# A change to a kernel

A Trainium2 kernel in Tile. Each change is traced through the code before it is run; then its result is given, and at the end why.

## The inputs

From the reference program:

~~~python
D_MODEL = 1024
BATCH = 1
SEQ = 256
DEPTH = 1
N_HEADS = 8
HEAD_DIM = 128
ATTN_WIDTH = N_HEADS * HEAD_DIM
CONV_WIDTH = 1024
CONV_K = 3
MOBA_BLOCK = 256
MOBA_TOPK = 3
Q_CHUNK = 8
N_BUCKETS = 32
MAX_DISTANCE = 128
EPS = 1e-6
IN_WIDTHS = (ATTN_WIDTH, ATTN_WIDTH, ATTN_WIDTH, ATTN_WIDTH,
             CONV_WIDTH, CONV_WIDTH, CONV_WIDTH, CONV_WIDTH,
             D_MODEL, D_MODEL)
IN_COLS = sum(IN_WIDTHS)
IN_OFFSETS = tuple(int(o) for o in np.cumsum(IN_WIDTHS)[:-1])
kernel_name = "moba_shortconv_gated_hybrid_layer"
_drawn_inputs = setup_inputs
def setup_inputs(seed: int = 0) -> dict:
    key = jax.random.key(seed)
    ks = jax.random.split(key, 13)
    nrm = jax.random.normal
    f32 = jnp.float32
    return {
        "x": nrm(ks[0], (BATCH, SEQ, D_MODEL), f32),
        "c": nrm(ks[1], (BATCH, D_MODEL), f32),
        "norm_g": 1.0 + 0.05 * nrm(ks[2], (DEPTH, D_MODEL), f32),
        "w_ada": 0.5 * D_MODEL ** -0.5 * nrm(ks[3], (DEPTH, D_MODEL, 3 * D_MODEL), f32),
        "b_ada": 0.1 * nrm(ks[4], (DEPTH, 3 * D_MODEL), f32),
        "w_in": D_MODEL ** -0.5 * nrm(ks[5], (DEPTH, D_MODEL, IN_COLS), f32),
        "conv_w": CONV_K ** -0.5 * nrm(ks[6], (DEPTH, CONV_K, CONV_WIDTH), f32),
        "w_o_attn": ATTN_WIDTH ** -0.5 * nrm(ks[7], (DEPTH, ATTN_WIDTH, D_MODEL), f32),
        "w_o_conv": CONV_WIDTH ** -0.5 * nrm(ks[8], (DEPTH, CONV_WIDTH, D_MODEL), f32),
        "w_out": D_MODEL ** -0.5 * nrm(ks[9], (DEPTH, D_MODEL, D_MODEL), f32),
        "rel_bias": 0.5 * nrm(ks[10], (N_BUCKETS, N_HEADS), f32),
        "final_g": 1.0 + 0.05 * nrm(ks[11], (D_MODEL,), f32),
    }
def setup_inputs(seed=0):
    import zlib
    import numpy as np
    out = dict(_drawn_inputs(seed))
    spreads = {}
    factors = {'norm_g': 3.329, 'rel_bias': 4.818}
    for name, (base, spread) in spreads.items():
        noise = np.random.default_rng([zlib.crc32(name.encode()), seed]).standard_normal(out[name].shape)
        drawn = base * np.exp(spread * noise) if base else spread * noise
        out[name] = __import__('jax').numpy.asarray(drawn.astype(out[name].dtype))
    for name, factor in factors.items():
        out[name] = (out[name] * factor).astype(out[name].dtype)
    return out
~~~

## The kernel

This version passes the check below.

~~~python
import math
from contextlib import ExitStack
import numpy as np
import concourse.bass as bass
import concourse.tile as tile
from concourse import mybir
from concourse.masks import make_identity
from concourse._compat import with_exitstack
F32 = mybir.dt.float32
F32R = mybir.dt.float32r
AF = mybir.ActivationFunctionType
ALU = mybir.AluOpType
PSUM = bass.MemoryType.PSUM
P = 128
D = 1024
S = 256
NH = 8
KT = D // P
NT = 16
EPS = 1e-6
NEG = -1.0e30
BLK = {n: i * D for i, n in enumerate(("q", "k", "v", "ga", "cb", "cc", "cx", "gc", "ma", "mc"))}
WARM = 4
WARM2 = 6
EARLYC = 2
HALF = 8
AHEAD = 3
VCUT = 640
NATIVES = [16, 2, 0, 0, 0, 0, 0, 0]
CUTS0 = (0, 2, 3, 4)
UNITS = ([("ada", i) for i in range(KT)] + [("gate", i) for i in range(4)]
         + [("v", n, kh) for n in range(2) for kh in range(2)]
         + [(b, j) for b in ("cc", "cx", "cb", "ga", "gc", "ma", "mc", "oa", "oc") for j in range(4)]
         + [("wo", n, kh) for n in range(2) for kh in range(2)])
UNIT = {key: i for i, key in enumerate(UNITS)}
@with_exitstack
def layer_kernel(ctx: ExitStack, tc, x, c, vec, wp_all, slab_all, onehot, final_g, out):
    nc = tc.nc
    x, out = x[0], out[0]
    const = ctx.enter_context(tc.tile_pool(name="const", bufs=1))
    big = ctx.enter_context(tc.tile_pool(name="big", bufs=1))
    wp = ctx.enter_context(tc.tile_pool(name="wp", bufs=3))
    tp = ctx.enter_context(tc.tile_pool(name="tp", bufs=2))
    ps = ctx.enter_context(tc.tile_pool(name="ps", bufs=1, space=PSUM))
    RAW_BUFS = 5
    def bank(name):
        return ps.tile([P, 512], F32, tag="acc", name=name, bufs=8)
    def raw_tile(shape, name):
        return wp.tile(shape, F32, tag="raw", name=name, bufs=RAW_BUFS)
    def load(key, name):
        t = raw_tile([P, 2048], name)
        nc.sync.dma_start(t, wp_all[UNIT[key]])
        return t
    def split(raw, shape, name, n=1, pin=lambda i: i):
        hi = wp.tile(shape, F32R, tag="hi", name=name + "h")
        lo = wp.tile(shape, F32R, tag="lo", name=name + "l")
        w = shape[1] // n
        for i in range(n):
            s = slice(i * w, (i + 1) * w)
            pin(nc.scalar.activation(hi[:, s], raw[:, s], AF.Copy))
            pin(nc.vector.tensor_sub(lo[:, s], raw[:, s], hi[:, s].bitcast(F32)))
        return hi, lo
    pin = tc.keep_in_program_order
    H = big.tile([P, KT, 512], F32R, tag="H", name="H")
    QK = big.tile([P, 2 * NH, S], F32, tag="QK", name="QK")
    V = big.tile([P, 2, D], F32, tag="V", name="V")
    xx = big.tile([P, 4, D], F32, tag="GA", name="xx")
    xnT = big.tile([P, KT, S], F32, tag="BI", name="xnT")
    csb = big.tile([P, D], F32, tag="AG", name="csb")
    crow = big.tile([1, D], F32, tag="GB", name="crow")
    vecs = const.tile([56, P], F32, name="vecs")
    oneh = const.tile([32, 3 * P + NH], F32, name="oneh")
    ident = const.tile([P, P], F32, name="ident")
    ones = const.tile([P, P], F32, name="ones")
    mhalf = const.tile([P, 1], F32, name="mhalf")
    vT = const.tile([P, 56], F32, name="vT")
    rv = const.tile([NH, 3 * P], F32, name="rv")
    scs = const.tile([P, KT, 2], F32, name="scs")
    parts = const.tile([P, KT, 2, 5], F32, name="parts")
    gcol = const.tile([P, KT], F32, name="gcol")
    gpart = const.tile([P, KT, 2], F32, name="gpart")
    adas, slabs, hfs, his, los = {}, {}, {}, {}, {}
    def load_ada(i, cuts):
        adas[i] = big.tile([P, 2048], F32, tag=("AT", "YB", "V")[i % 3], name=f"ada{i}")
        for a, b in zip(cuts, cuts[1:]):
            pin(nc.sync.dma_start(adas[i][:, a * 512:b * 512], wp_all[UNIT["ada", i]][:, a * 512:b * 512]))
    def load_wide(i):
        adas[i] = big.tile([P, 2048], F32, tag=("AT", "YB", "V")[i % 3], name=f"ada{i}")
        for s in range(2):
            pin(nc.sync.dma_start(adas[i][:, s * D:(s + 1) * D], wp_all[UNIT["ada", i]][:, s * D:(s + 1) * D]))
    def load_slab(i, h):
        if h == 0:
            slabs[i] = raw_tile([P, NT * P], f"slab{i}")
        cols = slice(HALF * P, NT * P) if h else slice(0, HALF * P)
        pin(nc.sync.dma_start(slabs[i][:, cols], slab_all[i * P:(i + 1) * P, cols]))
    def load_ktile(i):
        load_slab(i, 0)
        if i + 1 < KT:
            load_wide(i + 1)
        load_slab(i, 1)
    pin(nc.sync.dma_start(crow, c))
    pin(nc.sync.dma_start(xx[:, 0, :], x[0:P, :]))
    pin(nc.sync.dma_start(xx[:, 1, :], x[P:2 * P, :]))
    load_ada(0, CUTS0)
    for h in range(2):
        load_slab(0, h)
    load_wide(1)
    for i in range(1, AHEAD):
        load_ktile(i)
    nc.vector.memset(ones, 1.0)
    nc.vector.memset(mhalf, -0.5)
    nc.vector.memset(parts[:, :, :, 2:4], 0.0)
    make_identity(nc, ident)
    nc.gpsimd.dma_start(vecs, vec)
    nc.gpsimd.dma_start(oneh, onehot)
    nc.gpsimd.memset(rv[:, 0:127], NEG)
    warmup = const.tile([P, 1], F32, name="warmup")
    pin(nc.scalar.activation(warmup, mhalf, AF.Sigmoid))
    wt = bank("wt")
    def warm(n):
        for _ in range(n):
            pin(nc.tensor.matmul(wt[:, 0:P], ones, ones, start=True, stop=True))
    def rms_scale(ss, name):
        ms = tp.tile([P, 1], F32, tag="ms", name=name + "m")
        pin(nc.vector.tensor_scalar(ms, ss, 1.0 / D, EPS, op0=ALU.mult, op1=ALU.add))
        r = tp.tile([P, 1], F32, tag="rs", name=name + "r")
        nc.gpsimd.tensor_tensor(r, ms, mhalf, op=ALU.pow)
        return r
    def ada_dot(i, cuts, n):
        for a, b in zip(cuts, cuts[1:]):
            w = (b - a) * 256
            for s in range(2):
                for q in range(0, w, n):
                    k = a * 256 + q
                    src = adas[i][:, a * 512 + s * w + q:a * 512 + s * w + q + n]
                    pin(nc.vector.tensor_tensor_reduce(src, src, csb[:, k:k + n], vT[:, i:i + 1] if s else 1.0, 0.0,
                                                       ALU.mult, ALU.add, parts[:, i, s, k // n:k // n + 1]))
                    yield
        pin(nc.vector.reduce_sum(scs[:, i, :], parts[:, i], axis=mybir.AxisListType.X))
    def wide_dot(i):
        for s in range(2):
            src = adas[i][:, s * D:(s + 1) * D]
            pin(nc.vector.tensor_tensor_reduce(src, src, csb, vT[:, i:i + 1] if s else 1.0, modb[:, i, s:s + 1],
                                               ALU.mult, ALU.add, scs[:, i, s:s + 1]))
    def run(gen, n=9):
        for _ in range(n):
            next(gen, None)
    def modulated(i, dst):
        pin(nc.scalar.activation(dst, xnT[:, i, :], AF.Identity, scale=scs[:, i, 1:2], bias=scs[:, i, 0:1]))
    def full_h(i):
        hfs[i] = tp.tile([P, S], F32, tag="low", name=f"hf{i}", bufs=4)
        modulated(i, hfs[i])
    def high_h(i):
        modulated(i, H[:, i, 0:S])
    def low_h(i):
        pin(nc.vector.tensor_sub(H[:, i, S:2 * S], hfs[i], H[:, i, 0:S].bitcast(F32)))
    def span(i, h):
        m = NT - NATIVES[i]
        return range(0, min(HALF, m)) if h == 0 else range(HALF, m)
    def split_slab(i, h):
        if h == 0:
            his[i] = wp.tile([P, NT * P], F32R, tag="hi", name=f"slab{i}h")
            los[i] = wp.tile([P, NT * P], F32R, tag="lo", name=f"slab{i}l")
        js = span(i, h)
        cols = slice(js[0] * P, (js[-1] + 1) * P)
        pin(nc.scalar.activation(his[i][:, cols], slabs[i][:, cols], AF.Copy))
    def low_slab(i, h, n=1):
        js = span(i, h)
        w = len(js) * P // n
        for c0 in range(js[0] * P, (js[-1] + 1) * P, w):
            cols = slice(c0, c0 + w)
            pin(nc.vector.tensor_sub(los[i][:, cols], slabs[i][:, cols], his[i][:, cols].bitcast(F32)))
    def passes(i, acc):
        a, b = span(i, 0), span(i, 1)
        nat = range(NT - NATIVES[i], NT)
        hh, hl = H[:, i, 0:S], H[:, i, S:2 * S]
        opened = set()
        order = ((his, hh, a, 0), (los, hh, a, 0), (his, hl, a, 1), (slabs, hfs[i], nat, 1), (his, hh, b, 0),
                 (his, hl, b, 0), (los, hh, b, 1))
        for w, x, js, last in order:
            for j in js:
                pin(nc.tensor.matmul(acc[j // 2][:, (j % 2) * S:(j % 2 + 1) * S], w[i][:, j * P:(j + 1) * P], x,
                                     start=(i == 0 and j // 2 not in opened), stop=(i == KT - 1 and last == 1),
                                     skip_group_check=True))
                opened.add(j // 2)
    def xn_trans(t, k):
        c0 = (k % 2) * S + t * P
        pin(nc.tensor.transpose(px[k // 2][:, c0:c0 + P], xx[:, 2 + t, k * P:(k + 1) * P], ident))
    def xn_copy(g):
        dst = xnT[:, 2 * g:2 * g + 2, :].rearrange("p a b -> p (a b)")
        if g % 2 == 0:
            pin(nc.scalar.activation(dst, px[g], AF.Copy))
        else:
            pin(nc.vector.tensor_copy(dst, px[g]))
    ss = tp.tile([P, 2], F32, name="ss")
    warm(WARM)
    pc = [bank(f"pc{n}") for n in range(2)]
    for n in range(2):
        pin(nc.tensor.matmul(pc[n], ones[0:1, :], crow[:, n * 512:(n + 1) * 512], start=True, stop=True))
    pv = bank("pv")
    pin(nc.tensor.transpose(pv[:, 0:56], vecs, ident[0:56, 0:56]))
    px = [bank(f"px{g}") for g in range(4)]
    warm(WARM2)
    def silu_part(n):
        cols = slice(n * 512, (n + 1) * 512)
        pin(nc.scalar.activation(csb[:, cols], pc[n], AF.Sigmoid))
        pin(nc.vector.tensor_mul(csb[:, cols], csb[:, cols], pc[n]))
    def square(t):
        pin(nc.scalar.activation(xx[:, 2 + t, :], xx[:, t, :], AF.Square, accum_out=ss[:, t:t + 1]))
    silu_part(0)
    square(0)
    r0 = rms_scale(ss[:, 0:1], "r0")
    pin(nc.vector.tensor_copy(vT, pv[:, 0:56]))
    modb = vT[:, 8:24].rearrange("p (k s) -> p k s", s=2)
    pin(nc.vector.scalar_tensor_tensor(modb[:, :, 1], modb[:, :, 1], 1.0, vT[:, 0:KT], op0=ALU.add, op1=ALU.mult))
    pin(nc.vector.tensor_copy(parts[:, :, :, 4], modb))
    silu_part(1)
    square(1)
    dot = ada_dot(0, CUTS0, 256)
    run(dot, EARLYC)
    r1 = rms_scale(ss[:, 1:2], "r1")
    run(dot)
    pin(nc.scalar.activation(xx[:, 2, :], xx[:, 0, :], AF.Copy, scale=r0))
    for k in range(2):
        xn_trans(0, k)
    pin(nc.scalar.activation(xx[:, 3, 0:256], xx[:, 1, 0:256], AF.Copy, scale=r1))
    for k in range(2):
        xn_trans(1, k)
    pin(nc.scalar.activation(xx[:, 3, 256:], xx[:, 1, 256:], AF.Copy, scale=r1))
    xn_copy(0)
    for k in range(2, KT):
        xn_trans(0, k)
    for k in range(2, KT):
        xn_trans(1, k)
    pb = wt[0:NH, P:512]
    pin(nc.tensor.matmul(pb, oneh[:, 3 * P:], oneh[:, 0:3 * P], start=True, stop=True))
    full_h(0)
    xn_copy(1)
    xn_copy(3)
    xn_copy(2)
    pin(nc.scalar.activation(H[:, 0, 0:S], hfs[0], AF.Copy))
    low_h(0)
    pin(nc.scalar.activation(rv[:, 127:], pb[:, 127:], AF.Copy))
    rvd = tc.dram_tile([NH, 3 * P], F32, name="rvd")
    nc.gpsimd.dma_start(rvd, rv)
    acc = [bank(f"acc{j}") for j in range(NT // 2)]
    for i in range(KT):
        if i + AHEAD < KT:
            load_ktile(i + AHEAD)
        if i:
            split_slab(i, 1)
        if i + 1 < KT:
            wide_dot(i + 1)
        if i:
            low_slab(i, 1)
        passes(i, acc)
        if i + 2 < KT:
            split_slab(i + 1, 0)
            high_h(i + 1)
            full_h(i + 1)
            low_slab(i + 1, 0)
            low_h(i + 1)
        elif i + 1 < KT:
            high_h(i + 1)
            split_slab(i + 1, 0)
            full_h(i + 1)
            low_slab(i + 1, 0, 2)
            low_h(i + 1)
    def evac(j, on_vector):
        dst, src = QK[:, 2 * j:2 * j + 2, :], acc[j].rearrange("p (a b) -> p a b", a=2)
        scale = float(P) ** -0.5 if 2 * j < NH else 1.0
        if not on_vector:
            pin(nc.scalar.activation(dst, src, AF.Copy, scale=scale))
        elif 2 * j < NH:
            pin(nc.vector.tensor_scalar_mul(dst, src, scale))
        else:
            pin(nc.vector.tensor_copy(dst, src))
    def vsplit(kh):
        raw = load(("v", 0, kh), f"wv0{kh}").rearrange("p (k n) -> p k n", k=4)
        return split(raw, [P, 4, 512], f"v0{kh}", 2, pin)
    v0 = []
    for j in range(NT // 2):
        if j < 2:
            evac(j, j == 0)
            v0.append(vsplit(j))
        else:
            evac(j, j % 2 == 1)
    BI = big.tile([P, NH, 256], F32, tag="BI", name="BI")
    nc.scalar.dma_start(BI, bass.AP(tensor=rvd.tensor, offset=rvd.offset, ap=[[1, P], [3 * P, NH], [1, 256]]))
    def fold(a, dst, name):
        low = tp.tile([P, S], F32, tag="low", name="low" + name, bufs=4)
        nc.scalar.activation(low, a[:, S:], AF.Copy)
        nc.vector.tensor_add(dst, a[:, 0:S], low)
    def tmp(tag, name, bufs=2):
        return tp.tile([P, 2, S], F32, tag=tag, name=name, bufs=bufs)
    def unit(key, rhs, dst):
        name = f"{key[0]}{key[1]}"
        raw = load(key, "w" + name).rearrange("p (k n) -> p k n", k=KT)
        hi, lo = split(raw, [P, KT, 256], name)
        for t in range(2):
            a = bank(f"a{name}{t}")
            cols = slice(t * P, (t + 1) * P)
            for k in range(KT):
                nc.tensor.matmul(a, hi[:, k, cols], rhs[:, k, :], start=(k == 0), stop=False)
                nc.tensor.matmul(a[:, S:], lo[:, k, cols], rhs[:, k, 0:S], start=False, stop=(k == KT - 1))
            fold(a, dst[:, t, :], f"{name}{t}")
        return dst
    def put(src, dst, j, pin=lambda i: i):
        pin(nc.scalar.activation(dst[:, 2 * j:2 * j + 2, 0:S], src, AF.Copy))
        pin(nc.vector.tensor_sub(dst[:, 2 * j:2 * j + 2, S:], src, dst[:, 2 * j:2 * j + 2, 0:S].bitcast(F32)))
    def rows_mm(a, xs, t, hi, lo, k0, cols, first, last):
        for k4 in range(4):
            k = k0 + k4
            xh = xs[:, k, t * P:(t + 1) * P]
            xl = xs[:, k, S + t * P:S + (t + 1) * P]
            nc.tensor.matmul(a, xh, hi[:, k4, cols], start=(first and k4 == 0), stop=False)
            nc.tensor.matmul(a, xh, lo[:, k4, cols], start=False, stop=False)
            nc.tensor.matmul(a, xl, hi[:, k4, cols], start=False, stop=(last and k4 == 3))
    for n in range(2):
        av = [bank(f"av{n}{t}") for t in range(2)]
        for kh in range(2):
            if n == 0:
                hi, lo = v0[kh]
            else:
                raw = load(("v", n, kh), f"wv{n}{kh}").rearrange("p (k n) -> p k n", k=4)
                hi, lo = split(raw, [P, 4, 512], f"v{n}{kh}")
            for t in range(2):
                rows_mm(av[t], H, t, hi, lo, 4 * kh, slice(0, 512), kh == 0, kh == 1)
        for t in range(2):
            nc.scalar.activation(V[:, t, 512 * n:512 * (n + 1)], av[t], AF.Copy)
    def gate_part(i):
        t = load(("gate", i), f"gate{i}")
        for d in range(2):
            b = 2 * i + d
            for q in range(2):
                src = t[:, (2 * d + q) * 512:(2 * d + q + 1) * 512]
                nc.vector.tensor_tensor_reduce(src, src, csb[:, q * 512:(q + 1) * 512], 1.0,
                                               0.0 if q else vT[:, 24 + b:25 + b], ALU.mult, ALU.add,
                                               gpart[:, b, q:q + 1])
        nc.vector.tensor_add(gcol[:, 2 * i:2 * i + 2], gpart[:, 2 * i:2 * i + 2, 0], gpart[:, 2 * i:2 * i + 2, 1])
    AT = big.tile([P, NH, S], F32, tag="AT", name="AT")
    heads = {}
    AX = big.tile([P, 2, 1536], F32R, tag="GA", name="AX")
    def halves(h, c0, w):
        t = AX[:, h % 2, c0:c0 + 2 * w]
        return t[:, 0:w], t[:, w:]
    def att_prep(h):
        for src, c0, w in ((QK[:, h, P:], 0, P), (QK[:, NH + h, :], 2 * P, S), (V[:, 0, h * P:(h + 1) * P], 6 * P, P)):
            hi, lo = halves(h, c0, w)
            nc.scalar.activation(hi, src, AF.Copy)
            nc.vector.tensor_sub(lo, src, hi.bitcast(F32))
    def att_scores(h):
        pS = bank(f"pS{h}")
        q, k = QK[:, h, :], QK[:, NH + h, :]
        nc.tensor.matmul(pS[:, 0:P], q[:, 0:P], k[:, 0:P], start=True, stop=True)
        (qh, ql), (kh, kl) = halves(h, 0, P), halves(h, 2 * P, S)
        nc.tensor.matmul(pS[:, P:384], qh, kh, start=True, stop=False)
        nc.tensor.matmul(pS[:, P:384], qh, kl, start=False, stop=False)
        nc.tensor.matmul(pS[:, P:384], ql, kh, start=False, stop=True)
        L = tp.tile([P, 384], F32, tag="L", name=f"L{h}")
        mx = tp.tile([P, 6], F32, tag="mx", name=f"mx{h}")
        nc.vector.tensor_tensor_reduce(L[:, 0:P], pS[:, 0:P], BI[:, h, 0:P][:, ::-1], 1.0, -3.0e38, ALU.add, ALU.max,
                                       mx[:, 0:1])
        nc.vector.tensor_tensor_reduce(L[:, P:], pS[:, P:384], BI[:, h, :][:, ::-1], 1.0, -3.0e38, ALU.add, ALU.max,
                                       mx[:, 1:2])
        nc.vector.tensor_scalar_mul(mx[:, 2:4], mx[:, 0:2], -1.0)
        E = tp.tile([P, 384], F32, tag="E", name=f"E{h}")
        nc.scalar.activation(E[:, 0:P], L[:, 0:P], AF.Exp, bias=mx[:, 2:3], accum_out=mx[:, 4:5])
        nc.scalar.activation(E[:, P:], L[:, P:], AF.Exp, bias=mx[:, 3:4], accum_out=mx[:, 5:6])
        rr = tp.tile([P, 2], F32, tag="rr", name=f"rr{h}")
        nc.vector.reciprocal(rr, mx[:, 4:6])
        nc.scalar.activation(E[:, 0:P], E[:, 0:P], AF.Copy, scale=rr[:, 0:1])
        nc.vector.tensor_scalar_mul(E[:, P:], E[:, P:], rr[:, 1:2])
        heads[h] = E
    def att_trans(h):
        E = heads[h]
        pT = bank(f"pT{h}")
        for b in range(3):
            nc.tensor.transpose(pT[:, b * P:(b + 1) * P], E[:, b * P:(b + 1) * P], ident)
        hi, lo = halves(h, 8 * P, S)
        nc.scalar.activation(hi, pT[:, 0:S], AF.Copy)
        nc.vector.tensor_sub(lo, pT[:, 0:S], hi.bitcast(F32))
        ET = tp.tile([P, P], F32, tag="ET", name=f"ET{h}")
        nc.scalar.activation(ET, pT[:, S:384], AF.Copy)
        heads[h] = ET
    def att_out(h):
        ET = heads[h]
        pO = bank(f"pO{h}")
        cols = slice(h * P, (h + 1) * P)
        (vh, vl), (eh, el) = halves(h, 6 * P, P), halves(h, 8 * P, S)
        nc.tensor.matmul(pO[:, 0:S], vh, eh, start=True, stop=False)
        nc.tensor.matmul(pO[:, 0:S], vh, el, start=False, stop=False)
        nc.tensor.matmul(pO[:, 0:S], vl, eh, start=False, stop=False)
        nc.tensor.matmul(pO[:, P:S], V[:, 1, cols], ET, start=False, stop=True)
        nc.scalar.activation(AT[:, h, :], pO[:, 0:S], AF.Copy)
    YB = big.tile([P, KT, S], F32, tag="YB", name="YB")
    slots = [[] for _ in range(14)]
    for h in range(NH):
        s = (h * 3) // 2
        slots[max(s - 1, 0)].append((att_prep, h))
        slots[s].append((att_scores, h))
        slots[s + 1].append((att_trans, h))
        slots[s + 2].append((att_out, h))
    def run_slot(i):
        for f, h in slots[i]:
            f(h)
    n = 0
    for j in range(4):
        cc = unit(("cc", j), H, tmp("cc", f"cc{j}"))
        run_slot(n)
        n += 1
        cx = unit(("cx", j), H, tmp("cx", f"cx{j}"))
        run_slot(n)
        nc.vector.tensor_mul(cc, cc, cx)
        y = tmp("y", f"y{j}")
        for t in range(2):
            i = 2 * j + t
            nc.scalar.activation(y[:, t, :], cc[:, t, :], AF.Copy, scale=vT[:, 48 + i:49 + i])
            nc.vector.scalar_tensor_tensor(y[:, t, 1:], cc[:, t, 0:S - 1], vT[:, 40 + i:41 + i], y[:, t, 1:],
                                           op0=ALU.mult, op1=ALU.add)
            nc.vector.scalar_tensor_tensor(y[:, t, 2:], cc[:, t, 0:S - 2], vT[:, 32 + i:33 + i], y[:, t, 2:],
                                           op0=ALU.mult, op1=ALU.add)
        n += 1
        cb = unit(("cb", j), H, tmp("cx", f"cb{j}"))
        nc.vector.tensor_mul(YB[:, 2 * j:2 * j + 2, :], cb, y)
        run_slot(n)
        n += 1
    GA = big.tile([P, KT, 512], F32R, tag="GA", name="GA")
    GC = big.tile([P, KT, 512], F32R, tag="QK", name="GC")
    def gated(blk, src, dst, j):
        g = unit((blk, j), H, tmp("cc", f"{blk}{j}"))
        sgm = tmp("y", f"s{blk}{j}")
        nc.scalar.activation(sgm, g, AF.Sigmoid)
        nc.vector.tensor_mul(g, g, sgm)
        nc.vector.tensor_mul(g, g, src[:, 2 * j:2 * j + 2, :])
        put(g, dst, j)
    for j in range(4):
        gated("gc", YB, GC, j)
        if j == 0:
            run_slot(n)
    for j in range(4):
        gated("ga", AT, GA, j)
    gb = big.tile([P, D], F32, tag="GB", name="gb")
    XR = big.tile([P, 2, D], F32, tag="YB", name="XR")
    SA = big.tile([P, KT, S], F32, tag="V", name="SA")
    SC = big.tile([P, KT, S], F32, tag="BI", name="SC")
    for blk, dst in (("ma", SA), ("mc", SC)):
        for j in range(4):
            m = unit((blk, j), H, tmp("cc", f"{blk}{j}"))
            nc.scalar.activation(dst[:, 2 * j:2 * j + 2, :], m, AF.Sigmoid)
            if j % 2 == 0:
                gate_part((0 if blk == "ma" else 2) + j // 2)
    pgt = bank("pgt")
    nc.tensor.transpose(pgt[0:KT, 0:P], gcol, ident)
    grow = tp.tile([KT, P], F32, tag="mx", name="grow")
    nc.scalar.activation(grow, pgt[0:KT, 0:P], AF.Copy)
    gd = tc.dram_tile([KT, P], F32, name="gd")
    nc.scalar.dma_start(gd, grow)
    nc.scalar.dma_start(gb, bass.AP(tensor=gd.tensor, offset=gd.offset, ap=[[0, P], [1, D]]))
    nc.sync.dma_start(XR, x.rearrange("(t p) d -> p t d", p=P))
    M = big.tile([P, KT, 512], F32R, tag="H", name="M")
    wo = {}
    def wo_split(n, kh, pin=lambda i: i):
        raw = load(("wo", n, kh), f"wo{n}{kh}").rearrange("p (k n) -> p k n", k=4)
        if n:
            g = gb[:, D - S:]
            g = bass.AP(tensor=g.tensor, offset=g.offset, ap=[g.ap[0], [0, 4], g.ap[1]])
            pin(nc.vector.tensor_mul(raw[:, :, S:], raw[:, :, S:], g))
        wo[n, kh] = split(raw, [P, 4, 512], f"o{n}{kh}", 1, pin)
    for j in range(4):
        ya = unit(("oa", j), GA, tmp("cc", f"ya{j}"))
        nc.vector.tensor_mul(ya, ya, SA[:, 2 * j:2 * j + 2, :])
        yc = unit(("oc", j), GC, tmp("cx", f"yc{j}"))
        nc.vector.tensor_mul(yc, yc, SC[:, 2 * j:2 * j + 2, :])
        nc.vector.tensor_add(ya, ya, yc)
        if j == 3:
            for kh in range(2):
                wo_split(0, kh)
        put(ya, M, j, pin if j == 3 else lambda i: i)
    wo_split(1, 0, pin)
    wo_split(1, 1)
    TT = big.tile([P, 2, D], F32, tag="AT", name="TT")
    SQ = big.tile([P, 2, 512], F32, tag="V", name="SQ")
    fg = big.tile([P, D], F32, tag="AG", name="fg")
    nc.sync.dma_start(fg, bass.AP(tensor=final_g.tensor, offset=final_g.offset, ap=[[0, P], [1, D]]))
    s8 = const.tile([P, 8], F32, name="s8")
    def residual(a, t, c0, w, slot, dst=None, scale=1.0, init=0.0):
        cols = slice(c0, c0 + w)
        g = slice(c0, min(c0 + w, D - S))
        if g.stop > c0:
            nc.vector.tensor_mul(TT[:, t, g], a[:, 0:g.stop - c0], gb[:, g])
            nc.vector.tensor_add(TT[:, t, g], TT[:, t, g], XR[:, t, g])
        if g.stop < c0 + w:
            r = slice(g.stop, c0 + w)
            nc.vector.tensor_add(TT[:, t, r], a[:, g.stop - c0:w], XR[:, t, r])
        if w == 512:
            nc.scalar.activation(SQ[:, t, 0:w], TT[:, t, cols], AF.Square, accum_out=s8[:, slot:slot + 1])
        else:
            nc.vector.tensor_tensor_reduce(SQ[:, t, 0:w], TT[:, t, cols], TT[:, t, cols], scale, init, ALU.mult,
                                           ALU.add, s8[:, slot:slot + 1] if dst is None else dst)
        return cols
    def pregain(t, cols, src=None):
        nc.vector.tensor_mul(TT[:, t, cols], TT[:, t, cols] if src is None else src, fg[:, cols])
    def partial(s0, n):
        tot = s8[:, s0:s0 + 1]
        for q in range(1, n):
            nc.vector.tensor_add(tot, tot, s8[:, s0 + q:s0 + q + 1])
        nc.vector.tensor_scalar(tot, tot, 1.0 / D, EPS, op0=ALU.mult, op1=ALU.add)
        return tot
    def finish(t, ms, cols, src=None):
        r = tp.tile([P, 1], F32, tag="rs", name=f"rf{t}")
        nc.gpsimd.tensor_tensor(r, ms, mhalf, op=ALU.pow)
        pregain(t, cols, src)
        nc.vector.tensor_scalar_mul(TT[:, t, 0:VCUT], TT[:, t, 0:VCUT], r)
        nc.sync.dma_start(out[t * P:(t + 1) * P, 0:VCUT], TT[:, t, 0:VCUT])
        nc.scalar.activation(TT[:, t, VCUT:], TT[:, t, VCUT:], AF.Copy, scale=r)
        nc.scalar.dma_start(out[t * P:(t + 1) * P, VCUT:], TT[:, t, VCUT:])
    for n in range(2):
        w2 = []
        for kh in range(2):
            w2.append(wo[n, kh])
        if n == 0:
            ao = [bank(f"ao{t}") for t in range(2)]
            for kh in range(2):
                for t in range(2):
                    rows_mm(ao[t], M, t, *w2[kh], 4 * kh, slice(0, 512), kh == 0, kh == 1)
            for t in range(2):
                pregain(t, residual(ao[t], t, 0, 512, 4 * t))
        else:
            tot = partial(0, 1)
            a = bank("ao2")
            for kh in range(2):
                rows_mm(a, M, 0, *w2[kh], 4 * kh, slice(0, 512), kh == 0, kh == 1)
            cols = residual(a, 0, 512, 512, 1)
            ms = tp.tile([P, 1], F32, tag="ms", name="ms0")
            nc.vector.scalar_tensor_tensor(ms, s8[:, 1:2], 1.0 / D, tot, op0=ALU.mult, op1=ALU.add)
            finish(0, ms, cols)
            a = bank("ao3")[:, 0:S]
            for kh in range(2):
                rows_mm(a, M, 1, *w2[kh], 4 * kh, slice(0, S), kh == 0, kh == 1)
            pregain(1, residual(a, 1, 512, S, 5))
            tot = partial(4, 2)
            a = bank("ao4")[:, 0:S]
            for kh in range(2):
                rows_mm(a, M, 1, *w2[kh], 4 * kh, slice(S, 2 * S), kh == 0, kh == 1)
            ms = tp.tile([P, 1], F32, tag="ms", name="ms1")
            finish(1, ms, residual(a, 1, D - S, S, 6, ms, 1.0 / D, tot))
_BUCKET_START = list(range(17)) + [19, 21, 24, 27, 31, 35, 40, 46, 52, 59, 67, 77, 87, 99, 113]
def _onehot():
    e = np.zeros((32, 384), np.float32)
    for dist in range(256):
        b = max(i for i in range(32) if _BUCKET_START[i] <= dist)
        e[b, 127 + dist] = 1.0
    return e
def _cols(w, c0):
    return w[:, c0:c0 + 256].reshape(KT, P, 256).transpose(1, 0, 2).reshape(P, 2048)
def _rows(w, c0, kh):
    return w[kh * 512:(kh + 1) * 512, c0:c0 + 512].reshape(4, P, 512).transpose(1, 0, 2).reshape(P, 2048)
def _ada(w, cols, cuts):
    t = [w[:, c0:c0 + P].T for c0 in cols]
    return np.concatenate([h[:, a * 256:b * 256] for a, b in zip(cuts, cuts[1:]) for h in t], axis=1)
def _layout(inp):
    w_ada, w_in = inp["w_ada"][0], inp["w_in"][0]
    w_o = {"oa": inp["w_o_attn"][0], "oc": inp["w_o_conv"][0]}
    units = []
    for key in UNITS:
        blk = key[0]
        if blk == "ada":
            units.append(_ada(w_ada, [key[1] * P, D + key[1] * P], (0, 4) if key[1] else CUTS0))
        elif blk == "gate":
            units.append(_ada(w_ada, [2 * D + (2 * key[1] + d) * P for d in range(2)], (0, 4)))
        elif blk == "v":
            units.append(_rows(w_in, BLK["v"] + 512 * key[1], key[2]))
        elif blk == "wo":
            units.append(_rows(inp["w_out"][0], 512 * key[1], key[2]))
        elif blk in w_o:
            units.append(_cols(w_o[blk], 256 * key[1]))
        else:
            units.append(_cols(w_in, BLK[blk] + 256 * key[1]))
    b_ada = inp["b_ada"].reshape(3, KT, P)
    vec = np.concatenate([inp["norm_g"].reshape(KT, P), b_ada[0:2].transpose(1, 0, 2).reshape(2 * KT, P), b_ada[2],
                          inp["conv_w"].reshape(3 * KT, P)])
    return {"x": inp["x"], "c": inp["c"], "vec": vec, "wp": np.stack(units), "slab": w_in[:, 0:NT * P],
            "onehot": np.concatenate([_onehot(), inp["rel_bias"]], axis=1), "final_g": inp["final_g"]}
def kernel(**inputs):
    import concourse.bacc as _bacc
    from concourse.bass_utils import run_bass_kernel_spmd as _run
    nc = _bacc.Bacc("TRN2", target_bir_lowering=False, num_devices=1)
    arrays, args = {}, []
    for name, a in _layout({n: np.asarray(a) for n, a in inputs.items()}).items():
        a = np.ascontiguousarray(a)
        arrays[f"in_{name}_dram"] = a
        args.append(nc.dram_tensor(f"in_{name}_dram", a.shape, mybir.dt.from_np(a.dtype), kind="ExternalInput").ap())
    args.append(nc.dram_tensor("out_0_dram", (1, S, D), F32, kind="ExternalOutput").ap())
    with tile.TileContext(nc) as tc:
        layer_kernel(tc, *args)
    r = _run(nc, [arrays], core_ids=[0])
    return r.results[0]["out_0_dram"]
~~~

## The check

Each version is built for the chip and then run in the instruction-level simulator with its race detector on. The run must end, and the outputs must be finite and agree with the reference within bounds. A version can fail by a data race, a semaphore race, a deadlock, NaN or inf, wrong values, a read of memory that it has not written, or a refusal by the build. The simulator fills memory that was never written with NaN and refuses most reads of bytes that still belong to an earlier tile. Tile gives a tile its slot at its first write; tiles of one tag take their slots in the order in which the code first writes them, while other ready work may be reordered; a deadlock over slots is found when the kernel is built.

## Change 1, to the kernel above

~~~diff
--- before.py
+++ after.py
@@ -21,13 +21,15 @@
 NEG = -1.0e30
 BLK = {n: i * D for i, n in enumerate(("q", "k", "v", "ga", "cb", "cc", "cx", "gc", "ma", "mc"))}
 WARM = 4
-WARM2 = 6
-EARLYC = 2
+WARM2 = 1
+WARM3 = 1
+WARM4 = 2
+CROW = 96
 HALF = 8
 AHEAD = 3
 VCUT = 640
 NATIVES = [16, 2, 0, 0, 0, 0, 0, 0]
-CUTS0 = (0, 2, 3, 4)
+CUTS0 = (0, 2, 4)
 UNITS = ([("ada", i) for i in range(KT)] + [("gate", i) for i in range(4)]
          + [("v", n, kh) for n in range(2) for kh in range(2)]
          + [(b, j) for b in ("cc", "cx", "cb", "ga", "gc", "ma", "mc", "oa", "oc") for j in range(4)]
@@ -67,7 +69,7 @@
     xx = big.tile([P, 4, D], F32, tag="GA", name="xx")
     xnT = big.tile([P, KT, S], F32, tag="BI", name="xnT")
     csb = big.tile([P, D], F32, tag="AG", name="csb")
-    crow = big.tile([1, D], F32, tag="GB", name="crow")
+    crow = big.tile([P, D], F32, tag="GB", name="crow")
     vecs = const.tile([56, P], F32, name="vecs")
     oneh = const.tile([32, 3 * P + NH], F32, name="oneh")
     ident = const.tile([P, P], F32, name="ident")
@@ -98,21 +100,23 @@
         if i + 1 < KT:
             load_wide(i + 1)
         load_slab(i, 1)
-    pin(nc.sync.dma_start(crow, c))
+    pin(nc.scalar.dma_start(vecs, vec))
+    pin(nc.sync.dma_start(crow[CROW:CROW + 1, :], c))
     pin(nc.sync.dma_start(xx[:, 0, :], x[0:P, :]))
     pin(nc.sync.dma_start(xx[:, 1, :], x[P:2 * P, :]))
     load_ada(0, CUTS0)
     for h in range(2):
         load_slab(0, h)
+    pin(nc.sync.dma_start(oneh, onehot))
     load_wide(1)
     for i in range(1, AHEAD):
         load_ktile(i)
-    nc.vector.memset(ones, 1.0)
+    pin(nc.vector.memset(ones, 1.0))
+    nc.gpsimd.memset(crow[0:CROW, 512:], 0.0)
+    pin(nc.vector.memset(crow[0:CROW, 0:512], 0.0))
     nc.vector.memset(mhalf, -0.5)
     nc.vector.memset(parts[:, :, :, 2:4], 0.0)
     make_identity(nc, ident)
-    nc.gpsimd.dma_start(vecs, vec)
-    nc.gpsimd.dma_start(oneh, onehot)
     nc.gpsimd.memset(rv[:, 0:127], NEG)
     warmup = const.tile([P, 1], F32, name="warmup")
     pin(nc.scalar.activation(warmup, mhalf, AF.Sigmoid))
@@ -120,12 +124,14 @@
     def warm(n):
         for _ in range(n):
             pin(nc.tensor.matmul(wt[:, 0:P], ones, ones, start=True, stop=True))
-    def rms_scale(ss, name):
+    def rms_diag(ss, name):
         ms = tp.tile([P, 1], F32, tag="ms", name=name + "m")
-        pin(nc.vector.tensor_scalar(ms, ss, 1.0 / D, EPS, op0=ALU.mult, op1=ALU.add))
+        pin(nc.gpsimd.tensor_scalar(ms, ss, 1.0 / D, EPS, op0=ALU.mult, op1=ALU.add))
         r = tp.tile([P, 1], F32, tag="rs", name=name + "r")
-        nc.gpsimd.tensor_tensor(r, ms, mhalf, op=ALU.pow)
-        return r
+        pin(nc.gpsimd.tensor_tensor(r, ms, mhalf, op=ALU.pow))
+        d = tp.tile([P, P], F32, tag="ET", name=name + "d")
+        pin(nc.scalar.activation(d, ident, AF.Copy, scale=r))
+        return d
     def ada_dot(i, cuts, n):
         for a, b in zip(cuts, cuts[1:]):
             w = (b - a) * 256
@@ -183,61 +189,54 @@
                                      start=(i == 0 and j // 2 not in opened), stop=(i == KT - 1 and last == 1),
                                      skip_group_check=True))
                 opened.add(j // 2)
-    def xn_trans(t, k):
+    def xn_trans(t, k, d):
         c0 = (k % 2) * S + t * P
-        pin(nc.tensor.transpose(px[k // 2][:, c0:c0 + P], xx[:, 2 + t, k * P:(k + 1) * P], ident))
-    def xn_copy(g):
-        dst = xnT[:, 2 * g:2 * g + 2, :].rearrange("p a b -> p (a b)")
-        if g % 2 == 0:
-            pin(nc.scalar.activation(dst, px[g], AF.Copy))
-        else:
-            pin(nc.vector.tensor_copy(dst, px[g]))
+        pin(nc.tensor.matmul(px[k // 2][:, c0:c0 + P], xx[:, t, k * P:(k + 1) * P], d, start=True, stop=True))
     ss = tp.tile([P, 2], F32, name="ss")
     warm(WARM)
     pc = [bank(f"pc{n}") for n in range(2)]
-    for n in range(2):
-        pin(nc.tensor.matmul(pc[n], ones[0:1, :], crow[:, n * 512:(n + 1) * 512], start=True, stop=True))
     pv = bank("pv")
-    pin(nc.tensor.transpose(pv[:, 0:56], vecs, ident[0:56, 0:56]))
     px = [bank(f"px{g}") for g in range(4)]
-    warm(WARM2)
+    def broadcast(n):
+        pin(nc.tensor.matmul(pc[n], ones[0:CROW + 1, :], crow[0:CROW + 1, n * 512:(n + 1) * 512], start=True,
+                             stop=True))
     def silu_part(n):
         cols = slice(n * 512, (n + 1) * 512)
         pin(nc.scalar.activation(csb[:, cols], pc[n], AF.Sigmoid))
         pin(nc.vector.tensor_mul(csb[:, cols], csb[:, cols], pc[n]))
     def square(t):
         pin(nc.scalar.activation(xx[:, 2 + t, :], xx[:, t, :], AF.Square, accum_out=ss[:, t:t + 1]))
+    broadcast(0)
+    pin(nc.tensor.transpose(pv[:, 0:56], vecs, ident[0:56, 0:56]))
+    broadcast(1)
+    square(0)
     silu_part(0)
-    square(0)
-    r0 = rms_scale(ss[:, 0:1], "r0")
-    pin(nc.vector.tensor_copy(vT, pv[:, 0:56]))
+    pin(nc.scalar.activation(vT, pv[:, 0:56], AF.Copy))
+    d0 = rms_diag(ss[:, 0:1], "r0")
+    square(1)
+    dot = ada_dot(0, CUTS0, 512)
+    run(dot, 2)
+    silu_part(1)
+    d1 = rms_diag(ss[:, 1:2], "r1")
     modb = vT[:, 8:24].rearrange("p (k s) -> p k s", s=2)
-    pin(nc.vector.scalar_tensor_tensor(modb[:, :, 1], modb[:, :, 1], 1.0, vT[:, 0:KT], op0=ALU.add, op1=ALU.mult))
-    pin(nc.vector.tensor_copy(parts[:, :, :, 4], modb))
-    silu_part(1)
-    square(1)
-    dot = ada_dot(0, CUTS0, 256)
-    run(dot, EARLYC)
-    r1 = rms_scale(ss[:, 1:2], "r1")
+    pin(nc.gpsimd.tensor_scalar_add(modb[:, :, 1], modb[:, :, 1], 1.0))
+    pin(nc.gpsimd.tensor_mul(modb[:, :, 1], modb[:, :, 1], vT[:, 0:KT]))
+    pin(nc.gpsimd.tensor_copy(parts[:, :, :, 4], modb))
     run(dot)
-    pin(nc.scalar.activation(xx[:, 2, :], xx[:, 0, :], AF.Copy, scale=r0))
-    for k in range(2):
-        xn_trans(0, k)
-    pin(nc.scalar.activation(xx[:, 3, 0:256], xx[:, 1, 0:256], AF.Copy, scale=r1))
-    for k in range(2):
-        xn_trans(1, k)
-    pin(nc.scalar.activation(xx[:, 3, 256:], xx[:, 1, 256:], AF.Copy, scale=r1))
-    xn_copy(0)
-    for k in range(2, KT):
-        xn_trans(0, k)
-    for k in range(2, KT):
-        xn_trans(1, k)
-    pb = wt[0:NH, P:512]
-    pin(nc.tensor.matmul(pb, oneh[:, 3 * P:], oneh[:, 0:3 * P], start=True, stop=True))
-    full_h(0)
-    xn_copy(1)
-    xn_copy(3)
-    xn_copy(2)
+    warm(WARM2)
+    for k in range(KT):
+        xn_trans(0, k, d0)
+    warm(WARM3)
+    for k in range(KT):
+        xn_trans(1, k, d1)
+    pb = pv[0:NH, P:512]
+    pin(nc.tensor.matmul(pb[:, 126:], oneh[:, 3 * P:], oneh[:, 126:3 * P], start=True, stop=True))
+    warm(WARM4)
+    hfs[0] = tp.tile([P, S], F32, tag="low", name="hf0", bufs=4)
+    pin(nc.scalar.activation(hfs[0], px[0][:, 0:S], AF.Identity, scale=scs[:, 0, 1:2], bias=scs[:, 0, 0:1]))
+    for g in range(1, 4):
+        pin(nc.vector.tensor_copy(xnT[:, 2 * g:2 * g + 2, :].rearrange("p a b -> p (a b)"), px[g]))
+    pin(nc.scalar.activation(xnT[:, 1, :], px[0][:, S:], AF.Copy))
     pin(nc.scalar.activation(H[:, 0, 0:S], hfs[0], AF.Copy))
     low_h(0)
     pin(nc.scalar.activation(rv[:, 127:], pb[:, 127:], AF.Copy))
~~~

### Trace

1. Hunks in order.
   - Constants: `WARM2 = 1`, new `WARM3`, `WARM4`, `CROW = 96`; `EARLYC` goes; `CUTS0 = (0, 2, 4)` alters both the host layout and the ada0 load.
   - `crow` grows from `[1, D]` to `[P, D]` in tag "GB".
   - `vecs` now loads on the scalar queue. `c` goes to row 96 of `crow`. `oneh` loads on sync.
   - Memsets fill `crow[0:96]`, half on vector and half on gpsimd; `ones` is pinned.
   - `rms_scale` becomes `rms_diag`: gpsimd mult/add and pow, then a scalar-engine diagonal in tp tag "ET".
   - `xn_trans` becomes a matmul by that diagonal; `xn_copy` goes.
   - Prologue reordered: `broadcast(n)`, `vT` copied by scalar, modb arithmetic on gpsimd, ada dots of 512, `pb` moved from bank `wt` to bank `pv`, `hfs[0]` made directly from `px[0]`.

2. Does `CUTS0` still agree between host and kernel? `_ada` emits h0[0:512], h1[0:512], h0[512:1024], h1[512:1024]. `load_ada` moves columns 0:1024 and 1024:2048. In `ada_dot(0, CUTS0, 512)`, w = 512:
   - cut (0,2), s=0: src 0:512, k=0, parts column 0.
   - cut (0,2), s=1: src 512:1024, column 0.
   - cut (2,4): src 1024:1536 and 1536:2048, csb 512:1024, column 1.

   Each source matches its h. `parts` has columns 0 and 1 from dots, 2:4 from the memset to 0.0, and 4 from modb. The reduce over five therefore reads written data and sums the right terms. Later K tiles use `wide_dot` with cuts (0,4), unchanged.

3. Does the generator run to its reduce, with inputs already written in code order? `run(dot, 2)` issues the two k=0 dots, which need csb 0:512 from `silu_part(0)` and `vT[:, 0:1]` from the scalar copy; both precede. `silu_part(1)` comes before the second `run(dot)`, which issues dots three and four, then the reduce. `parts[..., 4]` is written by `nc.gpsimd.tensor_copy` before that. Every input is produced ahead of its use.

4. Broadcast through 97 rows: `ones[0:97, :]` against `crow[0:97, n*512:...]`. Rows 0..95 are zeroed on columns 0:512 by vector and 512: by gpsimd; row 96 is the DMA of `c`, shape [1,1024]. Rows 97..127 are never read. The result per output partition is 1·c plus 96 zeros, equal to c. Output is 512 fp32, one bank. Operands start at partition 0, and the memsets span 0:96 from 0. Space: gb in the same tag is already `[P, D]`, and a one-row tile reserves all partitions, so nothing grows.

5. Is `rms_diag` right? gpsimd reads `ss` in SBUF, not PSUM, so the Trainium skill's GPSIMD restriction is not touched. ms = ss/D + EPS, r = ms^-0.5, and d = ident·r per partition, a diagonal of r. The matmul takes lhsT `xx[:, t, k*P:(k+1)*P]` as [token, feature] and rhs d as [token, token'], giving out[feature, token'] = x[token', feature]·r[token']. That is what the scaled transpose produced. `xx[:, t]` is only read; squares still land in `xx[:, 2+t]`. `ident` is complete before d through the dependency on it.

6. Slots of "ET": two bufs, d0 and d1 fill them, `ET0` follows. d0's last reader is the t=0 matmuls, d1's the t=1 matmuls, both before any head. "ms" and "rs" hold two each, with `ms0`/`rf0` far later. No waiting circle there.

7. PSUM slots: wt, pc0, pv, pc1, px0..px3 in first-write order make eight. `passes(0)` has m = 0, so both spans are empty and `nat` = 0..15 writes acc0..acc7, needing all eight freed. Last users: wt at `warm(WARM4)`, pc at `silu_part(1)`, px at the copies, pv at the `rv[:, 127:]` activation. All stand before the loop and none reads acc, so each slot is released.

8. Could pinned orders form a cycle?
   - Scalar: square0, sigmoid0, vT, d0, square1, sigmoid1, d1, hfs0.
   - gpsimd: ms0, r0, ms1, r1, modb steps.
   - Vector: ones, crow memset, mul0, two dots, mul1, two dots, reduce, px copies.
   - Tensor: warm, broadcast0, pv transpose, broadcast1, warm, t=0, warm, t=1, pb, warm.

   d0 waits r0, which waits square0. ms1 waits square1, which sits after d0. reduce waits modb, behind r1, behind square1. hfs0 waits the reduce and px[0]. All edges point forward. Unpinned memsets of `mhalf`, `parts` and the identity have no predecessors among these.

9. modb on gpsimd: add 1.0 to `modb[:, :, 1]`, multiply by `vT[:, 0:KT]`, giving (b+1)·norm_g, as the fused form did. All operands are SBUF fp32. The Trainium skill warns about Pool instructions reading partitions another core wrote; each core here reads its own partitions, and Tile supplies semaphores besides. Concurrent dots read `vT[:, 0:1]`, which gpsimd does not write.

10. `pb = pv[0:NH, P:512]` is 384 wide. The matmul writes pb 126..383 with 258 columns of oneh (126..383). The activation reads pb 127 onward, so every read column is written; rv 0:127 holds NEG. Its start flag clears bits in bank pv, not data, and vT has read columns 0:56 before, ordered by Tile's bank tracking. The px matmuls each start and stop on disjoint columns, never accumulating, so the cleared bits are harmless.

11. Who reads `xnT[:, 0, :]`, which nobody writes now? `modulated` runs only for i+1 ≥ 1 in the loop, and `full_h(0)` is gone. `hfs[0]` comes from `px[0][:, 0:S]`, which is k=0 for both token halves. `xnT[:, 1]` comes from `px[0][:, S:]`, and 2..7 from px1..px3. `H[:, 0, 0:S]` and `low_h(0)` use `hfs[0]`. The missing plane has no reader.

12. px[0] is read twice on scalar, others once on vector: separate banks. pc is read by sigmoid on scalar and then by the vector multiply, which waits for csb. No unordered bank pair appears.

13. Weighing: no fault found. The riskiest new access is the 97-row read of `crow`; it closes with the two memsets of `crow[0:CROW, ...]` plus the DMA into row `CROW`. Residual doubt lies in builder acceptance of gpsimd helper forms such as `tensor_scalar_add`, which no printed line exercises on that engine. The forecast is a pass.

Verdict before the run: it passes the check (chance of passing: 88 in 100).

### Result

The version passed the check. It also gave the right result on a Trainium2 chip.

## Why change 1 passed

A near version read memory that it had not written, or went out of bounds:

~~~text
RuntimeError: Attempt to read data for sbuf tensor parts_85 (id: 21) accessed memory that's partially uninitialized
~~~

From that version to this one:

~~~diff
--- before.py
+++ after.py
@@ -218,8 +218,4 @@
     run(dot, 2)
     silu_part(1)
-    run(dot)
-    warm(WARM2)
-    for k in range(KT):
-        xn_trans(0, k, d0)
     d1 = rms_diag(ss[:, 1:2], "r1")
     modb = vT[:, 8:24].rearrange("p (k s) -> p k s", s=2)
@@ -227,4 +223,8 @@
     pin(nc.gpsimd.tensor_mul(modb[:, :, 1], modb[:, :, 1], vT[:, 0:KT]))
     pin(nc.gpsimd.tensor_copy(parts[:, :, :, 4], modb))
+    run(dot)
+    warm(WARM2)
+    for k in range(KT):
+        xn_trans(0, k, d0)
     warm(WARM3)
     for k in range(KT):
~~~

The weak point is the order of the generator's last resumption against the write of column 4 of `parts`. The second `run(dot)` issues dots three and four and then `reduce_sum(scs[:, i, :], parts[:, i], ...)`, which reads five columns for each s. Columns 0 and 1 come from the dots, 2 and 3 from `memset(parts[:, :, :, 2:4], 0.0)`, and column 4 only from `nc.gpsimd.tensor_copy(parts[:, :, :, 4], modb)`. Here that copy stands before `run(dot)`, so the read gets a wait on the Pool write.

In the near version `run(dot)` stood before `rms_diag(ss[:, 1:2], "r1")` and the modb lines. The reduce then preceded the only writer of column 4 in the code, and a dependency taken from code order makes the writer wait for the reader. The message, "sbuf tensor parts_85 ... partially uninitialized", fits: four columns of five were written. The message names only the tensor, but in the printed code the reduce in `ada_dot` is the only instruction that reads `parts`. The first `run(dot, 2)` may stay early, because it reads no `parts` and no `modb`.

The rule comes from the code and the message: a read needs its writer earlier in program order.

`xnT[:, 0, :]` has no writer, but `full_h(0)` is gone and later uses start at plane 1.

The trace in hindsight. Step 3 decided it: it placed the write of `parts[..., 4]` before the second `run(dot)`, and step 2 listed all five columns with their writers. The near run confirms that this order matters. Step 13 ranked the 97-row read of `crow` as the riskiest access, while the near failure lay at column 4 of `parts`. The result settles the open doubt of step 13, a guess about the builder: `nc.gpsimd.tensor_scalar_add` is accepted.

To carry over. When a reordering moves the resumption of a generator that ends in a reduction, list every column the reduction reads and check that each one's writer stands earlier in the code, including a bias column written by another engine.
